# A change to a kernel

A Trainium2 kernel in Tile. Each change is traced through the code before it is run; then its result is given, and at the end why.

## The inputs

From the reference program:

~~~python
D_MODEL = 1024
BATCH = 1
SEQ = 1024
DEPTH = 1
CHUNK = 128
SG_HEADS = 8
SG_WIDTH = D_MODEL
SG_HEAD_DIM = SG_WIDTH // SG_HEADS
CV_WIDTH = D_MODEL
CV_K = 31
FFN_DIM = 2816
FFN_K = 3
EPS = 1e-6
IN_COLS = 2 * SG_WIDTH + 2 * CV_WIDTH + 2 * D_MODEL
kernel_name = "hybrid_gmlp_conformer_convffn_encoder"
_drawn_inputs = setup_inputs
def setup_inputs(seed: int = 0) -> dict:
    key = jax.random.key(seed)
    ks = jax.random.split(key, 20)
    f32 = jnp.float32
    L, D = DEPTH, D_MODEL
    def nrm(k, shape, scale):
        return jax.random.normal(k, shape, f32) * scale
    return {
        "x": jax.random.normal(ks[0], (BATCH, SEQ, D), f32),
        "norm1_g": 1.0 + nrm(ks[1], (L, D), 0.02),
        "w_in": nrm(ks[2], (L, D, IN_COLS), D ** -0.5),
        "sg_ln_g": 1.0 + nrm(ks[3], (L, SG_WIDTH), 0.02),
        "sg_ln_b": nrm(ks[4], (L, SG_WIDTH), 0.02),
        "sg_w": nrm(ks[5], (L, SG_HEADS, CHUNK, CHUNK), CHUNK ** -0.5),
        "sg_b": 1.0 + nrm(ks[6], (L, SG_HEADS, CHUNK), 0.1),
        "w_a_out": nrm(ks[7], (L, SG_WIDTH, D), SG_WIDTH ** -0.5),
        "cv_dw_w": nrm(ks[8], (L, CV_K, CV_WIDTH), CV_K ** -0.5),
        "cv_dw_b": nrm(ks[9], (L, CV_WIDTH), 0.02),
        "cv_ln_g": 1.0 + nrm(ks[10], (L, CV_WIDTH), 0.02),
        "cv_ln_b": nrm(ks[11], (L, CV_WIDTH), 0.02),
        "w_b_out": nrm(ks[12], (L, CV_WIDTH, D), CV_WIDTH ** -0.5),
        "w_o": nrm(ks[13], (L, D, D), D ** -0.5),
        "norm2_g": 1.0 + nrm(ks[14], (L, D), 0.02),
        "w_up": nrm(ks[15], (L, D, 2 * FFN_DIM), D ** -0.5),
        "ffn_dw_w": nrm(ks[16], (L, FFN_K, FFN_DIM), FFN_K ** -0.5),
        "ffn_dw_b": nrm(ks[17], (L, FFN_DIM), 0.02),
        "w_down": nrm(ks[18], (L, FFN_DIM, D), FFN_DIM ** -0.5),
        "final_g": 1.0 + nrm(ks[19], (D,), 0.02),
    }
def setup_inputs(seed=0):
    import zlib
    import numpy as np
    out = dict(_drawn_inputs(seed))
    spreads = {}
    factors = {'norm1_g': 3.482,
     'sg_ln_g': 8.0,
     'sg_ln_b': 8.0,
     'cv_dw_b': 18.937,
     'cv_ln_g': 62.352,
     'cv_ln_b': 64.0,
     'norm2_g': 12.288,
     'ffn_dw_b': 16.894,
     'final_g': 8.047,
     'sg_b': 3.819}
    for name, (base, spread) in spreads.items():
        noise = np.random.default_rng([zlib.crc32(name.encode()), seed]).standard_normal(out[name].shape)
        drawn = base * np.exp(spread * noise) if base else spread * noise
        out[name] = __import__('jax').numpy.asarray(drawn.astype(out[name].dtype))
    for name, factor in factors.items():
        out[name] = (out[name] * factor).astype(out[name].dtype)
    return out
~~~

## The kernel

This version passes the check below.

~~~python
from collections import deque
from contextlib import ExitStack
import concourse.bass as bass
import concourse.tile as tile
from concourse import mybir
from concourse.masks import make_identity
from concourse._compat import with_exitstack
F32 = mybir.dt.float32
F32R = mybir.dt.float32r
AF = mybir.ActivationFunctionType
ALU = mybir.AluOpType
PSUM = bass.MemoryType.PSUM
DRAM = bass.MemoryType.DRAM
P = 128
D = 1024
S = 1024
KT = 8
HALF = 512
NF = 22
TAPS = 31
PAD = 15
EPS = 1e-6
GROUPS = [list(range(0, 7)), list(range(7, 14)), list(range(14, 22))]
V_N1, V_CW, V_CB, V_CG, V_CBB = 0, 8, 256, 264, 272
V_N2, V_FG, V_FW, V_FB, V_SG, V_SB = 280, 288, 296, 362, 384, 392
NVEC = 400
STEP = 9.8
@with_exitstack
def encoder_block(ctx, tc, xT, w_in, w_v, w_a, w_b, w_o, w_up, w_down, sgT, sgb, vec, out):
    nc = tc.nc
    V, A, PE, SP = nc.vector, nc.scalar, nc.tensor, nc.sync
    ctx.enter_context(tc.manual_schedule(engines={mybir.EngineType.PE}))
    cp = ctx.enter_context(tc.tile_pool(name="cp", bufs=1))
    ap_ = ctx.enter_context(tc.tile_pool(name="ap", bufs=16))
    wp = ctx.enter_context(tc.tile_pool(name="wp", bufs=3))
    sp_ = ctx.enter_context(tc.tile_pool(name="sp", bufs=15))
    pp = ctx.enter_context(tc.tile_pool(name="pp", bufs=4, space=PSUM))
    dp = ctx.enter_context(tc.tile_pool(name="dp", bufs=1, space=DRAM))
    counter = [0]
    def nm(s):
        counter[0] += 1
        return f"{s}{counter[0]}"
    def abig(shape, dt=F32R):
        return ap_.tile(shape, dt, tag="a8", name=nm("a"))
    def sm(shape=(P, S), dt=F32):
        return sp_.tile(list(shape), dt, tag="s4", name=nm("s"))
    def bank2():
        return pp.tile([P, 2, HALF], F32, tag="ps", name=nm("ps"))
    vt = cp.tile([P, NVEC], F32, name="vt")
    ident = cp.tile([P, P], F32, name="ident")
    ones = cp.tile([P, P], F32, name="ones")
    eps = cp.tile([P, 1], F32, name="eps")
    csum = cp.tile([P, S], F32, name="csum")
    def vec_ap(base, i):
        return vt[:, base + i : base + i + 1]
    def split(dst_hi, dst_lo, src):
        A.copy(dst_hi, src)
        V.tensor_tensor(dst_lo, src, dst_hi.bitcast(F32), op=ALU.subtract)
    class Weights:
        def __init__(self):
            self.todo = deque()
            self.ready = deque()
        def add(self, src, shape, pool=None):
            self.todo.append((src, shape, pool))
        def fetch(self):
            if not self.todo:
                return
            src, shape, pool = self.todo.popleft()
            raw = sm(shape)
            SP.dma_start(raw, src)
            full = [shape[0], 2] + list(shape[1:])
            if pool is None:
                w = wp.tile(full, F32R, tag="w8", name=nm("w"))
            else:
                w = abig(full)
            split(w[:, 0], w[:, 1], raw)
            self.ready.append(w)
        def get(self, ahead=2):
            while len(self.ready) < ahead + 1 and self.todo:
                self.fetch()
            return self.ready.popleft()
    W = Weights()
    bg = deque()
    soon = deque()
    def pump(budget):
        while bg and budget > 0:
            cost, fn = bg.popleft()
            fn()
            budget -= cost
    def mm_half(ps, w, rhs, half, ks, first=True, last=True):
        n = len(ks)
        for i, k in enumerate(ks):
            for hw, hx in ((0, 0), (0, 1), (1, 0)):
                PE.matmul(
                    ps[:, half],
                    w[:, hw, k],
                    rhs(k, hx, half),
                    start=first and i == 0 and (hw, hx) == (0, 0),
                    stop=last and i == n - 1 and hw == 1,
                )
    def mm_both(ps, w, rhs, ks):
        n = len(ks)
        for i, k in enumerate(ks):
            if soon and i in (3, 7):
                soon.popleft()()
            for hw, hx in ((0, 0), (0, 1), (1, 0)):
                for half in range(2):
                    PE.matmul(
                        ps[:, half],
                        w[:, hw, k],
                        rhs(k, hx, half),
                        start=i == 0 and (hw, hx) == (0, 0),
                        stop=i == n - 1 and hw == 1,
                    )
    K8 = list(range(KT))
    def by_pair(tiles):
        return lambda k, h, half: tiles[half][k // 2][:, k % 2, h]
    def by_k(tiles):
        return lambda k, h, half: tiles[k][:, h, half * HALF : (half + 1) * HALF]
    def rstd_tok(ssum, dst):
        n = dst.shape[1]
        ps = bank2()
        for q in range(n):
            PE.matmul(ps[:, 0, q : q + 1], ssum[:, q * P : (q + 1) * P], ones[:, 0:1], start=True, stop=True)
        A.activation(dst, ps[:, 0, 0:n], AF.Sqrt, bias=eps, scale=1.0 / D)
        V.reciprocal(dst, dst)
    def rstd_bc(r):
        n = r.shape[1]
        ps = bank2()
        for q in range(n):
            PE.matmul(
                ps[:, q // 4, (q % 4) * P : (q % 4 + 1) * P],
                r[:, q : q + 1].to_broadcast([P, P]),
                ident,
                start=True,
                stop=True,
            )
        return ps.rearrange("p a b -> p (a b)")[:, 0 : n * P]
    def rtile(n):
        return cp.tile([P, n], F32, tag=f"r{n}", name=nm("r"), bufs=3)
    A.dma_start(vt, vec)
    make_identity(nc, ident)
    nc.gpsimd.memset(ones, 1.0)
    nc.gpsimd.memset(eps, EPS)
    WT = [P, KT, P]
    def win(kind, j):
        return w_in[{"u": 0, "a": 8, "g": 16, "ga": 24, "gb": 32}[kind] + j]
    order = [("a", 0), ("g", 0), ("a", 1), ("g", 1), ("a", 2), ("g", 2), ("a", 3), ("g", 3)]
    order += [("v", i) for i in range(8)]
    gates = [("ga", i) for i in range(8)] + [("gb", i) for i in range(8)]
    gi = iter(gates)
    for j in range(4, 8):
        order += [("a", j), ("g", j), next(gi), next(gi)]
    order += list(gi)
    order += [("u", i) for i in range(8)]
    for i, (kind, j) in enumerate(order):
        if kind == "v":
            W.add(w_v[j], [P, 2, HALF])
        else:
            W.add(win(kind, j), WT, "a" if i == 3 else None)
    for j in range(KT):
        W.add(w_a[j], WT)
    for j in range(KT):
        W.add(w_b[j], WT)
    for j in range(KT):
        W.add(w_o[j], WT, "a" if j >= 4 else None)
    for j in range(NF):
        W.add(w_up[j], WT)
        W.add(w_up[NF + j], WT)
        for g, ks in enumerate(GROUPS):
            if j == min(ks[-1] + 1, NF - 1):
                for jj in range(KT):
                    pool = "a" if g == 2 and jj >= 3 else None
                    W.add(w_down[jj, :, ks[0] : ks[-1] + 1], [P, len(ks), P], pool)
    NS = 3
    pss = [bank2() for _ in range(NS)]
    ws = []
    xs, xg = [], []
    ssum = csum
    for k in range(KT):
        if k < NS:
            W.fetch()
            ws.append(W.ready.popleft())
        x = sm()
        SP.dma_start(x, xT[k * P : (k + 1) * P])
        g = abig([P, 2, S])
        A.activation(g[:, 0], x, AF.Copy, scale=vec_ap(V_N1, k))
        V.scalar_tensor_tensor(
            g[:, 1], x, vec_ap(V_N1, k), g[:, 0].bitcast(F32), op0=ALU.mult, op1=ALU.subtract
        )
        xs.append(x)
        xg.append(g)
        q = sm()
        A.activation(q, x, AF.Square)
        if k == 0:
            V.tensor_copy(ssum, q)
        else:
            V.tensor_tensor(ssum, ssum, q, op=ALU.add)
    warm = rtile(1)
    A.activation(warm, eps, AF.Sqrt)
    W.fetch()
    x_rhs = lambda k, h, half: xg[k][:, h, half * HALF : (half + 1) * HALF]
    def start_mm(k, c):
        for hw, hx in ((0, 0), (0, 1), (1, 0)):
            for half in range(2):
                PE.matmul(
                    pss[c][:, half],
                    ws[c][:, hw, k],
                    x_rhs(k, hx, half),
                    start=k == 0 and (hw, hx) == (0, 0),
                    stop=k == KT - 1 and hw == 1,
                )
    rs = sm()
    r1 = rtile(8)
    nT = [None] * KT
    for k in range(KT):
        for c in range(NS):
            start_mm(k, c)
            if (k, c) == (4, 1):
                rstd_tok(ssum, r1)
            if (k, c) == (5, 0):
                A.copy(rs, rstd_bc(r1))
    for k in range(KT):
        V.scalar_tensor_tensor(xs[k], xs[k], vec_ap(V_N1, k), rs, op0=ALU.mult, op1=ALU.mult)
        n = abig([P, 2, S])
        split(n[:, 0], n[:, 1], xs[k])
        nT[k] = n
    n_rhs = by_k(nT)
    conv_d = dp.tile([KT, P, S], F32, name="conv_d")
    pend_a = {}
    def evac_a(ps, j, scale=None):
        t = sp_.tile([P, S + 2 * PAD], F32, tag="s4", name=nm("hb"))
        pend_a[j] = (ps, t)
        V.memset(t[:, 0:PAD], 0.0)
        V.memset(t[:, PAD + S :], 0.0)
        if scale is not None:
            V.tensor_tensor(t[:, PAD : PAD + S], ps.rearrange("p a b -> p (a b)"), scale, op=ALU.mult)
            pend_a[j] = (t[:, PAD : PAD + S], t)
    def evac_g(ps, j, scale=None):
        sg = sm()
        pg = ps.rearrange("p a b -> p (a b)")
        if scale is not None:
            V.tensor_tensor(sg, pg, scale, op=ALU.mult)
            pg = sg
        A.activation(sg, pg, AF.Sigmoid)
        psa, t = pend_a.pop(j)
        if scale is None and len(psa.shape) == 3:
            psa = psa.rearrange("p a b -> p (a b)")
        V.tensor_tensor(t[:, PAD : PAD + S], psa, sg, op=ALU.mult)
        box = {}
        def first():
            box[0], box[1] = sm(), sm()
            A.activation(box[0], t[:, 0:S], AF.Identity, bias=vec_ap(V_CB, j), scale=vec_ap(V_CW, j))
            A.activation(box[1], t[:, 1 : 1 + S], AF.Copy, scale=vec_ap(V_CW, 8 + j))
        def tap(k):
            def run():
                V.scalar_tensor_tensor(
                    box[k % 2], t[:, k : k + S], vec_ap(V_CW, k * 8 + j), box[k % 2], op0=ALU.mult, op1=ALU.add
                )
            return run
        def last():
            V.tensor_tensor(box[0], box[0], box[1], op=ALU.add)
            if j == 0:
                V.tensor_copy(csum, box[0])
            else:
                V.tensor_tensor(csum, csum, box[0], op=ALU.add)
            A.dma_start(conv_d[j], box[0])
        bg.append((0.0, first))
        for k in range(2, TAPS):
            bg.append((1.2, tap(k)))
        bg.append((2.3, last))
    cT = [None] * KT
    def conv_norm():
        mus = {}
        def mean():
            ps = bank2()
            for h in range(2):
                PE.matmul(ps[:, h], ones, csum[:, h * HALF : (h + 1) * HALF], start=True, stop=True)
            mu = sm()
            A.activation(mu, ps.rearrange("p a b -> p (a b)"), AF.Copy, scale=1.0 / D)
            mus["mu"] = mu
            bg.extend((2.3, dev(j)) for j in range(KT))
            bg.append((0.0, lambda: soon.append(var)))
        def load(j):
            mus[j] = sm()
            SP.dma_start(mus[j], conv_d[j])
        def add(j):
            q = mus.pop(("q", j))
            if j == 0:
                V.tensor_copy(csum, q)
            else:
                V.tensor_tensor(csum, csum, q, op=ALU.add)
        def dev(j):
            def run():
                if j == 0:
                    load(0)
                if j < KT - 1:
                    load(j + 1)
                t = mus.pop(j)
                V.tensor_tensor(t, t, mus["mu"], op=ALU.subtract)
                A.dma_start(conv_d[j], t)
                q = mus["q", j] = sm()
                A.activation(q, t, AF.Square)
                if j > 0:
                    add(j - 1)
                if j == KT - 1:
                    add(j)
            return run
        def var():
            mus["r"] = rtile(8)
            rstd_tok(csum, mus["r"])
            soon.append(var2)
        def var2():
            t = sm()
            A.copy(t, rstd_bc(mus["r"]))
            mus["r"] = t
            bg.extend((2.3, fin(j)) for j in range(KT))
        def low(j):
            c, t = mus.pop(("c", j))
            V.tensor_tensor(c[:, 1], t, c[:, 0].bitcast(F32), op=ALU.subtract)
            cT[j] = c
        def fin(j):
            def run():
                if j == 0:
                    load(0)
                if j < KT - 1:
                    load(j + 1)
                t = mus.pop(j)
                V.tensor_tensor(t, t, mus["r"], op=ALU.mult)
                A.activation(t, t, AF.Silu, bias=vec_ap(V_CBB, j), scale=vec_ap(V_CG, j))
                c = abig([P, 2, S])
                A.copy(c[:, 0], t)
                mus["c", j] = c, t
                if j > 0:
                    low(j - 1)
                if j == KT - 1:
                    low(j)
            return run
        soon.append(mean)
    v_d = dp.tile([S, D], F32, name="v_d")
    vst = cp.tile([P, KT, 2, 6], F32, name="vst")
    vmv = cp.tile([P, KT, 2], F32, name="vmv")
    vrs = cp.tile([P, KT], F32, name="vrs")
    vnb = cp.tile([P, KT], F32, name="vnb")
    amat = None
    sgHL = None
    mix_m = [None] * KT
    sg_raw = None
    def sg_setup():
        nonlocal amat, sgHL, sg_raw
        raw = sg_raw = sm([P, KT, P])
        SP.dma_start(raw, sgT)
        sgHL = abig([P, 2, KT, P])
        split(sgHL[:, 0], sgHL[:, 1], raw)
        amat = sm([P, KT, P])
        SP.dma_start(amat, sgb.partition_broadcast(P))
    def sg_bias():
        ps = bank2()
        for h in range(2):
            PE.matmul(ps[:, h], ones, sg_raw[:, 4 * h : 4 * h + 4], start=True, stop=True)
        pv = ps.rearrange("p a (b c) -> p (a b) c", c=P)
        for h in range(KT):
            V.scalar_tensor_tensor(
                amat[:, h], pv[:, h], vec_ap(V_SB, h), amat[:, h], op0=ALU.mult, op1=ALU.add
            )
    def v_block():
        for ch in range(2):
            pss = [bank2() for _ in range(4)]
            for kp in range(4):
                w = W.get()
                for m in range(KT):
                    for kk in range(2):
                        lt = nT[2 * kp + kk]
                        for hx, hw in ((0, 0), (0, 1), (1, 0)):
                            PE.matmul(
                                pss[m // 2][:, m % 2],
                                lt[:, hx, m * P : (m + 1) * P],
                                w[:, hw, kk],
                                start=kp == 0 and kk == 0 and (hx, hw) == (0, 0),
                                stop=kp == 3 and kk == 1 and hx == 1,
                            )
                    if kp == 3 and m % 2 == 1:
                        i = m // 2
                        t = sm([P, 2, HALF])
                        A.activation(t, pss[i], AF.Gelu_apprx_tanh)
                        for mm in range(2):
                            V.bn_stats(vst[:, 2 * i + mm, ch], t[:, mm])
                        A.dma_start(
                            v_d[2 * i * P : (2 * i + 2) * P, ch * HALF : (ch + 1) * HALF].rearrange(
                                "(m p) c -> p m c", p=P
                            ),
                            t,
                        )
                pump(STEP - (6.0 if kp == 3 else 1.2))
        for m in range(KT):
            V.bn_aggr(vmv[:, m], vst[:, m])
        A.activation(vrs, vmv[:, :, 1], AF.Sqrt, bias=eps)
        V.reciprocal(vrs, vrs)
        V.scalar_tensor_tensor(vnb, vmv[:, :, 0], -1.0, vrs, op0=ALU.mult, op1=ALU.mult)
    vhl = {}
    def mix_pre(m):
        t = sm()
        SP.dma_start(t, v_d[m * P : (m + 1) * P])
        A.activation(t, t, AF.Identity, bias=vnb[:, m : m + 1], scale=vrs[:, m : m + 1])
        vh = abig([P, 2, D])
        split(vh[:, 0], vh[:, 1], t)
        vhl[m] = vh
    def mix(m):
        if mix_m[0] is None:
            for i in range(3):
                pr = abig([P, 2, S], F32)
                mix_m[2 * i], mix_m[2 * i + 1] = pr[:, 0], pr[:, 1]
            mix_m[6], mix_m[7] = sm(), sm()
        vh = vhl.pop(m)
        ps = bank2()
        pv = ps.rearrange("p a (b c) -> p (a b) c", c=P)
        for h in range(KT):
            for hx, hw in ((0, 0), (0, 1), (1, 0)):
                PE.matmul(
                    pv[:, h], vh[:, hx, h * P : (h + 1) * P], sgHL[:, hw, h], start=(hx, hw) == (0, 0), stop=hx == 1
                )
        for h in range(KT):
            V.scalar_tensor_tensor(
                mix_m[h][:, m * P : (m + 1) * P], pv[:, h], vec_ap(V_SG, h), amat[:, h], op0=ALU.mult, op1=ALU.add
            )
    gate_d = {k: dp.tile([KT, P, S], F32, name=f"{k}_d") for k in ("ga", "gb")}
    def evac_gate(ps, kind, j):
        t = sm()
        A.activation(t, ps.rearrange("p a b -> p (a b)"), AF.Sigmoid)
        A.dma_start(gate_d[kind][j], t)
    sT = [None] * KT
    def evac_u(ps, j):
        t = sm()
        A.activation(t, ps.rearrange("p a b -> p (a b)"), AF.Gelu_apprx_tanh)
        V.tensor_tensor(t, t, mix_m[j], op=ALU.mult)
        s = abig([P, 2, S])
        split(s[:, 0], s[:, 1], t)
        sT[j] = s
    evac_a(pss[0], 0, rs)
    evac_g(pss[1], 0, rs)
    evac_a(pss[2], 1, rs)
    i = NS
    gate_n = 0
    while i < len(order):
        kind, j = order[i]
        if kind == "v":
            v_block()
            sg_bias()
            i += 8
            continue
        w = W.get()
        ps = bank2()
        mm_both(ps, w, n_rhs, K8)
        if kind == "a":
            evac_a(ps, j)
            cost = 1.2
        elif kind == "g":
            evac_g(ps, j)
            cost = 2.4
        elif kind in ("ga", "gb"):
            evac_gate(ps, kind, j)
            cost = 1.2
            if gate_n < 9:
                cost += 3.4
                if gate_n > 0:
                    mix(gate_n - 1)
                if gate_n < 8:
                    mix_pre(gate_n)
            gate_n += 1
        else:
            evac_u(ps, j)
            cost = 3.5
        if (kind, j) == ("a", 3):
            sg_setup()
        if (kind, j) == ("g", 7):
            bg.append((0.0, conv_norm))
        i += 1
        pump(STEP - cost)
    merged_d = dp.tile([KT, P, S], F32, name="merged_d")
    s_rhs, c_rhs = by_k(sT), by_k(cT)
    for j in range(KT):
        g = sm()
        SP.dma_start(g, gate_d["ga"][j])
        w = W.get()
        ps = bank2()
        mm_both(ps, w, s_rhs, K8)
        V.tensor_tensor(g, g, ps.rearrange("p a b -> p (a b)"), op=ALU.mult)
        A.dma_start(merged_d[j], g)
        pump(STEP - 2.4)
    while bg or soon:
        pump(1e9)
        if soon:
            soon.popleft()()
    mT = [None] * KT
    for j in range(KT):
        g = sm()
        SP.dma_start(g, gate_d["gb"][j])
        ma = sm()
        SP.dma_start(ma, merged_d[j])
        w = W.get()
        ps = bank2()
        mm_both(ps, w, c_rhs, K8)
        V.tensor_tensor(g, g, ps.rearrange("p a b -> p (a b)"), op=ALU.mult)
        V.tensor_tensor(g, g, ma, op=ALU.add)
        mg = abig([P, 2, S])
        split(mg[:, 0], mg[:, 1], g)
        mT[j] = mg
    m_rhs = by_k(mT)
    hT = [None] * KT
    n2 = [[None] * 4 for _ in range(2)]
    def evac_o(ps, j, half, ssum):
        cs = slice(half * HALF, (half + 1) * HALF)
        V.tensor_tensor(hT[j][:, cs], hT[j][:, cs], ps[:, half], op=ALU.add)
        q = sm([P, HALF])
        A.activation(q, hT[j][:, cs], AF.Square)
        if j == 0:
            V.tensor_copy(ssum, q)
        else:
            V.tensor_tensor(ssum, ssum, q, op=ALU.add)
    def norm2(half, r):
        cs = slice(half * HALF, (half + 1) * HALF)
        bc = rstd_bc(r)
        for kp in range(4):
            t = sm([P, 2, HALF])
            for kk in range(2):
                V.scalar_tensor_tensor(
                    t[:, kk], hT[2 * kp + kk][:, cs], vec_ap(V_N2, 2 * kp + kk), bc, op0=ALU.mult, op1=ALU.mult
                )
            n = abig([P, 2, 2, HALF])
            split(n[:, :, 0], n[:, :, 1], t)
            n2[half][kp] = n
    ssums = [csum[:, 0:HALF], csum[:, HALF:S]]
    for j in range(3):
        hT[j] = sm()
        SP.dma_start(hT[j], xT[j * P : (j + 1) * P])
        w = W.get()
        ps = bank2()
        mm_both(ps, w, m_rhs, K8)
        for half in range(2):
            evac_o(ps, j, half, ssums[half])
    tail = []
    for j in range(3, KT):
        hT[j] = sm()
        SP.dma_start(hT[j], xT[j * P : (j + 1) * P])
        w = W.get()
        ps = bank2()
        mm_half(ps, w, m_rhs, 0, K8)
        evac_o(ps, j, 0, ssums[0])
        tail.append((j, w))
    ra, rb = rtile(4), rtile(4)
    for j, w in tail:
        ps = bank2()
        mm_half(ps, w, m_rhs, 1, K8)
        evac_o(ps, j, 1, ssums[1])
        if j == 4:
            rstd_tok(ssums[0], ra)
        if j == 5:
            norm2(0, ra)
    n2_rhs = by_pair(n2)
    fT = {}
    def evac_up(pg, pv, j):
        g = pg.rearrange("p a b -> p (a b)")
        t = sm()
        A.activation(t, g, AF.Identity, bias=vec_ap(V_FB, j), scale=vec_ap(V_FW, NF + j))
        V.scalar_tensor_tensor(
            t[:, 1:S], g[:, 0 : S - 1], vec_ap(V_FW, j), t[:, 1:S], op0=ALU.mult, op1=ALU.add
        )
        V.scalar_tensor_tensor(
            t[:, 0 : S - 1], g[:, 1:S], vec_ap(V_FW, 2 * NF + j), t[:, 0 : S - 1], op0=ALU.mult, op1=ALU.add
        )
        A.activation(t, t, AF.Gelu_apprx_tanh)
        V.tensor_tensor(t, t, pv.rearrange("p a b -> p (a b)"), op=ALU.mult)
        f = abig([P, 2, S])
        split(f[:, 0], f[:, 1], t)
        fT[j] = f
    f_rhs = lambda k, h, half: fT[k][:, h, half * HALF : (half + 1) * HALF]
    def mm_down(ps, w, ks, half):
        n = len(ks)
        for i, k in enumerate(ks):
            for hw, hx in ((0, 0), (0, 1), (1, 0)):
                for hf in half:
                    PE.matmul(
                        ps[:, hf],
                        w[:, hw, i],
                        f_rhs(k, hx, hf),
                        start=i == 0 and (hw, hx) == (0, 0),
                        stop=i == n - 1 and hw == 1,
                    )
    def down(ks):
        for jj in range(KT):
            w = W.get()
            ps = bank2()
            mm_down(ps, w, ks, (0, 1))
            V.tensor_tensor(hT[jj], hT[jj], ps.rearrange("p a b -> p (a b)"), op=ALU.add)
    def up_full(j):
        wg = W.get()
        pg = bank2()
        mm_both(pg, wg, n2_rhs, K8)
        wv = W.get()
        pv = bank2()
        mm_both(pv, wv, n2_rhs, K8)
        evac_up(pg, pv, j)
    w0, w1, p0, p1 = W.get(), W.get(), bank2(), bank2()
    mm_half(p0, w0, n2_rhs, 0, K8)
    rstd_tok(ssums[1], rb)
    mm_half(p1, w1, n2_rhs, 0, K8)
    norm2(1, rb)
    w2, p2 = W.get(ahead=0), bank2()
    mm_half(p2, w2, n2_rhs, 0, K8)
    mm_half(p0, w0, n2_rhs, 1, K8)
    mm_half(p1, w1, n2_rhs, 1, K8)
    evac_up(p0, p1, 0)
    mm_half(p2, w2, n2_rhs, 1, K8)
    w3, p3 = W.get(), bank2()
    mm_both(p3, w3, n2_rhs, K8)
    evac_up(p2, p3, 1)
    for j in range(2, NF):
        up_full(j)
        for g in range(2):
            if j == GROUPS[g][-1] + 1:
                down(GROUPS[g])
    ks = GROUPS[2]
    pieces = [(0, 512), (512, 256), (768, 256)]
    ws = []
    def last_mm(p, jj):
        t0, n = pieces[p]
        if p == 0:
            ws.append(W.get())
        ps = bank2()
        pv = ps[:, 0, 0:n]
        for i, k in enumerate(ks):
            for hw, hx in ((0, 0), (0, 1), (1, 0)):
                PE.matmul(
                    pv,
                    ws[jj][:, hw, i],
                    fT[k][:, hx, t0 : t0 + n],
                    start=i == 0 and (hw, hx) == (0, 0),
                    stop=i == len(ks) - 1 and hw == 1,
                )
        h = hT[jj][:, t0 : t0 + n]
        V.tensor_tensor(h, h, pv, op=ALU.add)
        q = sm([P, n])
        A.activation(q, h, AF.Square)
        sc = csum[:, t0 : t0 + n]
        if jj == 0:
            V.tensor_copy(sc, q)
        else:
            V.tensor_tensor(sc, sc, q, op=ALU.add)
    rr = [rtile(n // P) for _, n in pieces]
    def final_a(p):
        t0, n = pieces[p]
        rstd_tok(csum[:, t0 : t0 + n], rr[p])
    def final_b(p):
        t0, n = pieces[p]
        bc = rstd_bc(rr[p])
        for jj in range(KT):
            h = hT[jj][:, t0 : t0 + n]
            V.scalar_tensor_tensor(h, h, vec_ap(V_FG, jj), bc, op0=ALU.mult, op1=ALU.mult)
            (SP if jj % 2 else A).dma_start(out[jj * P : (jj + 1) * P, t0 : t0 + n], h)
    for p in range(len(pieces)):
        for jj in range(KT):
            last_mm(p, jj)
            if p and jj == 1:
                final_a(p - 1)
            if p and jj == 3:
                final_b(p - 1)
    final_a(len(pieces) - 1)
    final_b(len(pieces) - 1)
def _layout(inputs):
    import numpy as np
    g = {k: np.asarray(v) for k, v in inputs.items()}
    def tiles(w):
        k, n = w.shape
        return np.ascontiguousarray(w.reshape(k // P, P, n // P, P).transpose(2, 1, 0, 3))
    def chan(v):
        v = v.reshape(-1, v.shape[-1] // P, P)
        return v.transpose(2, 0, 1).reshape(P, -1)
    w = g["w_in"][0]
    u, v, a, gg, ga, gb = (w[:, i * D : (i + 1) * D] for i in range(6))
    vec = np.concatenate(
        [
            chan(g["norm1_g"][0]), chan(g["cv_dw_w"][0]), chan(g["cv_dw_b"][0]), chan(g["cv_ln_g"][0]),
            chan(g["cv_ln_b"][0]), chan(g["norm2_g"][0]), chan(g["final_g"]), chan(g["ffn_dw_w"][0]),
            chan(g["ffn_dw_b"][0]), chan(g["sg_ln_g"][0]), chan(g["sg_ln_b"][0]),
        ],
        axis=1,
    )
    return {
        "xT": np.ascontiguousarray(g["x"][0].T),
        "w_in": np.concatenate([tiles(t) for t in (u, a, gg, ga, gb)]),
        "w_v": np.ascontiguousarray(v.reshape(4, 2, P, 2, HALF).transpose(3, 0, 2, 1, 4)).reshape(8, P, 2, HALF),
        "w_a": tiles(g["w_a_out"][0]),
        "w_b": tiles(g["w_b_out"][0]),
        "w_o": tiles(g["w_o"][0]),
        "w_up": tiles(g["w_up"][0]),
        "w_down": tiles(g["w_down"][0]),
        "sgT": np.ascontiguousarray(g["sg_w"][0].transpose(2, 0, 1)),
        "sgb": np.ascontiguousarray(g["sg_b"][0]),
        "vec": np.ascontiguousarray(vec),
    }
def kernel(**inputs):
    import numpy as np
    import concourse.bacc as bacc
    from concourse.bass_utils import run_bass_kernel_spmd
    nc = bacc.Bacc("TRN2", target_bir_lowering=False, num_devices=1, dynamic_dma_scratch_size=2048)
    arrays, args = {}, []
    for name, a in _layout(inputs).items():
        arrays[f"in_{name}"] = a
        args.append(nc.dram_tensor(f"in_{name}", a.shape, mybir.dt.from_np(a.dtype), kind="ExternalInput").ap())
    args.append(nc.dram_tensor("out_dram", (D, S), F32, kind="ExternalOutput").ap())
    with tile.TileContext(nc) as tc:
        encoder_block(tc, *args)
    r = run_bass_kernel_spmd(nc, [arrays], core_ids=[0])
    return np.ascontiguousarray(r.results[0]["out_dram"].T).reshape(1, S, D)
~~~

## The check

Each version is built for the chip and then run in the instruction-level simulator with its race detector on. The run must end, and the outputs must be finite and agree with the reference within bounds. A version can fail by a data race, a semaphore race, a deadlock, NaN or inf, wrong values, a read of memory that it has not written, or a refusal by the build. The simulator fills memory that was never written with NaN and refuses most reads of bytes that still belong to an earlier tile. Tile gives a tile its slot at its first write; tiles of one tag take their slots in the order in which the code first writes them, while other ready work may be reordered; a deadlock over slots is found when the kernel is built.

## Change 1, to the kernel above

~~~diff
--- before.py
+++ after.py
@@ -29,7 +29,7 @@
 def encoder_block(ctx, tc, xT, w_in, w_v, w_a, w_b, w_o, w_up, w_down, sgT, sgb, vec, out):
     nc = tc.nc
     V, A, PE, SP = nc.vector, nc.scalar, nc.tensor, nc.sync
-    ctx.enter_context(tc.manual_schedule(engines={mybir.EngineType.PE}))
+    ctx.enter_context(tc.manual_schedule(engines={V.engine, A.engine, PE.engine, SP.engine}))
     cp = ctx.enter_context(tc.tile_pool(name="cp", bufs=1))
     ap_ = ctx.enter_context(tc.tile_pool(name="ap", bufs=16))
     wp = ctx.enter_context(tc.tile_pool(name="wp", bufs=3))
@@ -59,26 +59,39 @@
     class Weights:
         def __init__(self):
             self.todo = deque()
+            self.raw = deque()
             self.ready = deque()
         def add(self, src, shape, pool=None):
             self.todo.append((src, shape, pool))
-        def fetch(self):
-            if not self.todo:
-                return
+        def issue(self, cuts=()):
             src, shape, pool = self.todo.popleft()
             raw = sm(shape)
-            SP.dma_start(raw, src)
+            edges = [0, *cuts, shape[1]]
+            for a, b in zip(edges, edges[1:]):
+                SP.dma_start(raw[:, a:b], src[:, a:b])
+            self.raw.append((raw, shape, pool))
+        def split(self, cuts=()):
+            raw, shape, pool = self.raw.popleft()
             full = [shape[0], 2] + list(shape[1:])
-            if pool is None:
-                w = wp.tile(full, F32R, tag="w8", name=nm("w"))
-            else:
-                w = abig(full)
-            split(w[:, 0], w[:, 1], raw)
+            w = wp.tile(full, F32R, tag="w8", name=nm("w")) if pool is None else abig(full)
+            edges = [0, *cuts, shape[1]]
+            for a, b in zip(edges, edges[1:]):
+                split(w[:, 0, a:b], w[:, 1, a:b], raw[:, a:b])
             self.ready.append(w)
-        def get(self, ahead=2):
-            while len(self.ready) < ahead + 1 and self.todo:
-                self.fetch()
-            return self.ready.popleft()
+            return w
+        def get(self, ahead=2, raws=1):
+            while (not self.ready) and (self.raw or self.todo):
+                if not self.raw:
+                    self.issue()
+                self.split()
+            w = self.ready.popleft()
+            while len(self.ready) < ahead and (self.raw or self.todo):
+                if not self.raw:
+                    self.issue()
+                self.split()
+            while len(self.raw) < raws and self.todo:
+                self.issue()
+            return w
     W = Weights()
     bg = deque()
     soon = deque()
@@ -179,16 +192,18 @@
     ssum = csum
     for k in range(KT):
         if k < NS:
-            W.fetch()
-            ws.append(W.ready.popleft())
+            W.issue()
         x = sm()
         SP.dma_start(x, xT[k * P : (k + 1) * P])
+        xs.append(x)
+        if k < NS:
+            ws.append(W.split())
+            W.ready.popleft()
         g = abig([P, 2, S])
         A.activation(g[:, 0], x, AF.Copy, scale=vec_ap(V_N1, k))
         V.scalar_tensor_tensor(
             g[:, 1], x, vec_ap(V_N1, k), g[:, 0].bitcast(F32), op0=ALU.mult, op1=ALU.subtract
         )
-        xs.append(x)
         xg.append(g)
         q = sm()
         A.activation(q, x, AF.Square)
@@ -198,7 +213,8 @@
             V.tensor_tensor(ssum, ssum, q, op=ALU.add)
     warm = rtile(1)
     A.activation(warm, eps, AF.Sqrt)
-    W.fetch()
+    W.issue()
+    W.split()
     x_rhs = lambda k, h, half: xg[k][:, h, half * HALF : (half + 1) * HALF]
     def start_mm(k, c):
         for hw, hx in ((0, 0), (0, 1), (1, 0)):
@@ -220,11 +236,13 @@
                 rstd_tok(ssum, r1)
             if (k, c) == (5, 0):
                 A.copy(rs, rstd_bc(r1))
-    for k in range(KT):
-        V.scalar_tensor_tensor(xs[k], xs[k], vec_ap(V_N1, k), rs, op0=ALU.mult, op1=ALU.mult)
-        n = abig([P, 2, S])
-        split(n[:, 0], n[:, 1], xs[k])
-        nT[k] = n
+    for k in range(KT + 1):
+        if k < KT:
+            V.scalar_tensor_tensor(xs[k], xs[k], vec_ap(V_N1, k), rs, op0=ALU.mult, op1=ALU.mult)
+            nT[k] = abig([P, 2, S])
+            A.copy(nT[k][:, 0], xs[k])
+        if k > 0:
+            V.tensor_tensor(nT[k - 1][:, 1], xs[k - 1], nT[k - 1][:, 0].bitcast(F32), op=ALU.subtract)
     n_rhs = by_k(nT)
     conv_d = dp.tile([KT, P, S], F32, name="conv_d")
     pend_a = {}
@@ -243,6 +261,7 @@
             V.tensor_tensor(sg, pg, scale, op=ALU.mult)
             pg = sg
         A.activation(sg, pg, AF.Sigmoid)
+        pump(1.2)
         psa, t = pend_a.pop(j)
         if scale is None and len(psa.shape) == 3:
             psa = psa.rearrange("p a b -> p (a b)")
@@ -270,6 +289,7 @@
             bg.append((1.2, tap(k)))
         bg.append((2.3, last))
     cT = [None] * KT
+    fins = []
     def conv_norm():
         mus = {}
         def mean():
@@ -314,7 +334,7 @@
             t = sm()
             A.copy(t, rstd_bc(mus["r"]))
             mus["r"] = t
-            bg.extend((2.3, fin(j)) for j in range(KT))
+            fins.extend((2.3, fin(j)) for j in range(KT))
         def low(j):
             c, t = mus.pop(("c", j))
             V.tensor_tensor(c[:, 1], t, c[:, 0].bitcast(F32), op=ALU.subtract)
@@ -398,9 +418,11 @@
         V.reciprocal(vrs, vrs)
         V.scalar_tensor_tensor(vnb, vmv[:, :, 0], -1.0, vrs, op0=ALU.mult, op1=ALU.mult)
     vhl = {}
+    def mix_load(m):
+        t = vhl[m] = sm()
+        SP.dma_start(t, v_d[m * P : (m + 1) * P])
     def mix_pre(m):
-        t = sm()
-        SP.dma_start(t, v_d[m * P : (m + 1) * P])
+        t = vhl[m]
         A.activation(t, t, AF.Identity, bias=vnb[:, m : m + 1], scale=vrs[:, m : m + 1])
         vh = abig([P, 2, D])
         split(vh[:, 0], vh[:, 1], t)
@@ -432,9 +454,12 @@
     def evac_u(ps, j):
         t = sm()
         A.activation(t, ps.rearrange("p a b -> p (a b)"), AF.Gelu_apprx_tanh)
+        pump(1.2)
         V.tensor_tensor(t, t, mix_m[j], op=ALU.mult)
         s = abig([P, 2, S])
-        split(s[:, 0], s[:, 1], t)
+        A.copy(s[:, 0], t)
+        pump(1.2)
+        V.tensor_tensor(s[:, 1], t, s[:, 0].bitcast(F32), op=ALU.subtract)
         sT[j] = s
     evac_a(pss[0], 0, rs)
     evac_g(pss[1], 0, rs)
@@ -449,6 +474,15 @@
             i += 8
             continue
         w = W.get()
+        mixing = kind in ("ga", "gb") and gate_n < 10
+        if mixing:
+            if gate_n < 8:
+                mix_load(gate_n)
+            if gate_n > 1:
+                mix(gate_n - 2)
+            if 0 < gate_n < 9:
+                mix_pre(gate_n - 1)
+            gate_n += 1
         ps = bank2()
         mm_both(ps, w, n_rhs, K8)
         if kind == "a":
@@ -460,13 +494,6 @@
         elif kind in ("ga", "gb"):
             evac_gate(ps, kind, j)
             cost = 1.2
-            if gate_n < 9:
-                cost += 3.4
-                if gate_n > 0:
-                    mix(gate_n - 1)
-                if gate_n < 8:
-                    mix_pre(gate_n)
-            gate_n += 1
         else:
             evac_u(ps, j)
             cost = 3.5
@@ -475,36 +502,55 @@
         if (kind, j) == ("g", 7):
             bg.append((0.0, conv_norm))
         i += 1
-        pump(STEP - cost)
+        pump(STEP - cost - (3.4 if mixing else 0.0))
     merged_d = dp.tile([KT, P, S], F32, name="merged_d")
     s_rhs, c_rhs = by_k(sT), by_k(cT)
+    def load(src):
+        t = sm()
+        SP.dma_start(t, src)
+        return t
+    g = load(gate_d["ga"][0])
+    store = None
     for j in range(KT):
-        g = sm()
-        SP.dma_start(g, gate_d["ga"][j])
         w = W.get()
+        nxt = load(gate_d["ga"][j + 1]) if j < KT - 1 else None
         ps = bank2()
         mm_both(ps, w, s_rhs, K8)
+        if store:
+            A.dma_start(*store)
         V.tensor_tensor(g, g, ps.rearrange("p a b -> p (a b)"), op=ALU.mult)
-        A.dma_start(merged_d[j], g)
+        store = merged_d[j], g
+        g = nxt
+        bg.extend(fins)
+        fins.clear()
         pump(STEP - 2.4)
-    while bg or soon:
+    A.dma_start(*store)
+    while bg or soon or fins:
+        bg.extend(fins)
+        fins.clear()
         pump(1e9)
         if soon:
             soon.popleft()()
     mT = [None] * KT
+    def low_m(j, t):
+        V.tensor_tensor(mT[j][:, 1], t, mT[j][:, 0].bitcast(F32), op=ALU.subtract)
+    g, ma = load(gate_d["gb"][0]), load(merged_d[0])
+    late = None
     for j in range(KT):
-        g = sm()
-        SP.dma_start(g, gate_d["gb"][j])
-        ma = sm()
-        SP.dma_start(ma, merged_d[j])
         w = W.get()
+        if j < KT - 1:
+            nxt = load(gate_d["gb"][j + 1]), load(merged_d[j + 1])
         ps = bank2()
         mm_both(ps, w, c_rhs, K8)
         V.tensor_tensor(g, g, ps.rearrange("p a b -> p (a b)"), op=ALU.mult)
         V.tensor_tensor(g, g, ma, op=ALU.add)
-        mg = abig([P, 2, S])
-        split(mg[:, 0], mg[:, 1], g)
-        mT[j] = mg
+        mT[j] = abig([P, 2, S])
+        A.copy(mT[j][:, 0], g)
+        if late:
+            low_m(*late)
+        late = j, g
+        g, ma = nxt
+    low_m(*late)
     m_rhs = by_k(mT)
     hT = [None] * KT
     n2 = [[None] * 4 for _ in range(2)]
@@ -520,15 +566,23 @@
     def norm2(half, r):
         cs = slice(half * HALF, (half + 1) * HALF)
         bc = rstd_bc(r)
-        for kp in range(4):
-            t = sm([P, 2, HALF])
-            for kk in range(2):
-                V.scalar_tensor_tensor(
-                    t[:, kk], hT[2 * kp + kk][:, cs], vec_ap(V_N2, 2 * kp + kk), bc, op0=ALU.mult, op1=ALU.mult
-                )
-            n = abig([P, 2, 2, HALF])
-            split(n[:, :, 0], n[:, :, 1], t)
-            n2[half][kp] = n
+        late = None
+        for kp in range(5):
+            new = None
+            if kp < 4:
+                t = sm([P, 2, HALF])
+                for kk in range(2):
+                    V.scalar_tensor_tensor(
+                        t[:, kk], hT[2 * kp + kk][:, cs], vec_ap(V_N2, 2 * kp + kk), bc, op0=ALU.mult, op1=ALU.mult
+                    )
+                n = abig([P, 2, 2, HALF])
+                A.copy(n[:, :, 0], t)
+                n2[half][kp] = n
+                new = n, t
+            if late:
+                n, t = late
+                V.tensor_tensor(n[:, :, 1], t, n[:, :, 0].bitcast(F32), op=ALU.subtract)
+            late = new
     ssums = [csum[:, 0:HALF], csum[:, HALF:S]]
     for j in range(3):
         hT[j] = sm()
~~~

### Trace

1. The diff in order.
 - `manual_schedule` goes from PE alone to V, A, PE and SP.
 - `Weights` is divided into `issue` (an `s4` raw tile and its DMA) and `split` (a `w8` or `a8` tile); `get` pops first, then refills `ready` to 2 and `raw` to 1.
 - The prologue uses `issue`/`split`, and `xs.append` moves up.
 - The nT loop delays the low part by one trip (`a8`).
 - `evac_g` and `evac_u` gain `pump(1.2)`; `fins` holds the `fin` closures back.
 - `mix_load`, `mix_pre` and `mix` are staggered over 10 gates (`s4`, `a8`, `ps`).
 - The merge loops prefetch `g` and `ma`, and delay the store and the low parts (`s4`, `a8`).
 - `norm2` delays its low part by one trip.
 - The line `w0, w1, p0, p1 = W.get(), W.get(), bank2(), bank2()` and what follows it are not in the diff.

2. What the first hunk means. Previously only PE kept code order; a slot-blocked ScalarE or VectorE instruction could be passed by other ready work. Now V, A and SP keep code order too. The Trainium skill's PSUM page describes the ScalarE and VectorE queues as strict FIFO, so a blocked head stops everything behind it. The rule to test: at each first write of a tile, the tiles of that tag with accesses still to come in code order must number fewer than `bufs`. Otherwise the writer can wait for something behind itself.

3. Name lookup in `Weights.split`: does `split(w[:, 0, a:b], ...)` call the method? A method body does not see class scope, so the name is the enclosing function `split(dst_hi, dst_lo, src)`. With `cuts=()`, edges are [0, shape[1]], for example [0, 8], and cover the whole tile. The operands are unchanged.

4. Prologue. `w8` takes weights 0, 1 and 2, three slots. Weight 3 has pool "a". `a8` holds 8 `xg` plus that one. `s4` holds 8 `xs`, one raw and one or two `q`, below 15. `nT` brings `a8` to 9 once `xg` has been read by `start_mm`, which precedes it in code. The last trip, k = 8, writes only the low part of nT[7]. This hunk fits.

5. Steady state of `get`. First call: pop weight 3, split 4 and 5, issue 6. Next call: pop 4, ready [5], split 6, issue 7. Live in `w8`: 4, 5, 6, exactly 3. The call after that pops 5 and splits 7; weight 4's matmuls stand earlier in code, so its slot comes free. The pattern holds wherever one weight is used completely before the next `get`, which includes `v_block`.

6. Gates. gate_n = 0: `mix_load(0)`. 1: load 1, pre 0. 2: load 2, mix 0, pre 1. 8: mix 6, pre 7. 9: mix 7. `vhl[m]` holds the raw tile, then `vh`, and `mix` pops it after `mix_pre` has replaced it. Each read has its writer.

7. u phase, `a8` with 16 slots: 8 nT, 3 mix pairs, growing sT. Pair 0 is last read in `evac_u(1)`, pair 1 in 3, pair 2 in 5. At sT[1]: 8+3+2 = 13. At sT[5]: 8+1+6 = 15. At sT[7]: at most 16. Holding `fins` until the merge loop keeps cT out of this stretch; later 8 sT and 8 cT make 16.

8. Merge loops. `g` for j+1 is loaded before j's product; the store of j is issued after the matmuls of j+1, and the last after the loop. `merged_d[7]` is stored before the second loop prefetches it. `nxt` at j = 7 is stale but unused. `low_m(*late)` after the loop writes mT[7]'s low part before `m_rhs` is used.

9. w_o phase. Pools: j = 0..3 in `w8`, j = 4..7 in "a". Weight w_o[3] is kept in `tail`. At the `get` for w_o[7], `ready` is left with w_up[0] and w_up[22], so `w8` holds w_o[3], w_up[0], w_up[22]: 3. The raw waiting is w_up[1]. The second tail loop finishes with w_o[3].

10. Next, `w0, w1, p0, p1 = W.get(), W.get(), ...`. First `get`: pop w0 = w_up[0], ready [w_up[22]]; `while len(self.ready) < ahead` with ahead = 2 splits w_up[1] into w_o[3]'s slot. `w8`: w_up[0], w_up[22], w_up[1]: full. It issues w_up[23]. Second `get`: pop w1 = w_up[22], ready [w_up[1]]; one short of 2, so it splits w_up[23]. Its pool is `None` (`W.add(w_up[NF + j], WT)`), so this is a fourth `w8` tile with `bufs=3`.

11. Can any of the three slots come free ahead of that `A.copy`? Its instruction precedes in code everything after the line.
 - w_up[0] is last read by `mm_half(p0, w0, n2_rhs, 1, K8)`.
 - w_up[22] is last read by `mm_half(p1, w1, n2_rhs, 1, K8)`.
 - w_up[1] is last read by `mm_half(p2, w2, n2_rhs, 1, K8)`.
 All three read `n2[1]`, which `norm2(1, rb)` fills with `A.copy(n[:, :, 0], t)`, after `rstd_tok(ssums[1], rb)` has issued `A.activation(..., AF.Sqrt, ...)`. Both are ScalarE instructions and stand behind the blocked copy in code order. So the copy waits for a slot, the slot for PE, PE for `n2[1]`, and `n2[1]` for ScalarE behind the copy. The cycle closes.

12. Did the earlier kernel have the same four tiles? Its two `get` calls also fetched w_up[23] with three live, but ScalarE was not held to code order, so the Sqrt and the `norm2(1)` copies could pass the waiting split. That freedom is what hunk 1 removes. `W.get(ahead=0)` for `w2` shows care about refilling here, but its call comes after the blocked one.

13. Remaining places. PSUM here: p0, p1, one bank pair for `rstd_tok` and then one for `rstd_bc`, then p2; 4 suffice in code order. `n2[0]` and `n2[1]` in `a8`: 8 mT, w_o weights and 4 at j = 5 stay within 16. Nothing read before writing was found. `V.engine` and its fellows are not defined in the printed lines.

14. Weighing. The `w8` cycle depends on no timing: four tiles, three slots, and every release behind the waiting instruction on its own engine. No race or wrong value was found before it. The forecast is that slot allocation cannot proceed at the split of w_up[23], and that a deadlock is reported when the kernel is built.

Verdict before the run: it deadlocks (chance of passing: 5 in 100).

### Result

The version deadlocked.

~~~text
DeadlockException: Deadlock detected!
Tile w477_5309 (needed by I-5310, InstTensorCopy from kernel.py::57) is waiting for a slot of tag 'w8' of pool 'wp' (bufs=3); all of that tag's slots are held by w444_5051, w449_5087, w475_5304.
If the tiles on a line above must be live at the same time, raise bufs= for their tag or give some of them another tag.
  line 765, in kernel: with tile.TileContext(nc) as tc:
~~~

## Trying a fix

Steps 10 and 11 found this: w477_5309 is likely the high/low tile of w_up[23], and holders w444_5051, w449_5087 and w475_5304 those of w_up[0], w_up[22] and w_up[1]. The second `W.get()` must leave `ready` at one until the three releases precede the next split.

~~~diff
--- before.py
+++ after.py
@@ -655,5 +655,5 @@
         mm_both(pv, wv, n2_rhs, K8)
         evac_up(pg, pv, j)
-    w0, w1, p0, p1 = W.get(), W.get(), bank2(), bank2()
+    w0, w1, p0, p1 = W.get(), W.get(ahead=1), bank2(), bank2()
     mm_half(p0, w0, n2_rhs, 0, K8)
     rstd_tok(ssums[1], rb)
~~~

The second `get` now pops w_up[22], keeps w_up[1] ready and leaves w_up[23] raw. `W.get(ahead=0)` takes w_up[1]. The `get` for `w3` splits w_up[23], w_up[2] and w_up[24] after all matmuls of the three holders. Later `w8` stays at three, and `a8` peaks at 16 in the up loop. The raw occupies one `s4` slot longer, beside eight hT and few temporaries. A value or race fault hidden by the build failure remains the main risk. Chance of passing: 88 in 100.

The patched version passed the check.

The run confirms that the patched version builds and passes, though it was not run on a chip. It cures the cycle and gives up the early split of w_up[23]; no other hunk was tested alone. In the try's cause, "must leave `ready` at one until the three releases" overstates it: `W.get(ahead=0)` empties `ready`, and the split of w_up[23] needs one free slot, not three.

## Why change 1 failed

The deciding rule is Tile's slot rule together with what the results before and after change 1 show of `manual_schedule`: an engine named in it keeps code order, so a copy waiting for a slot holds all its successors on that engine. The kernel before change 1 has the same line and the same four tiles but listed PE alone, so ScalarE work could pass the waiting copy.

On a chip. The build stops while the instructions are being ordered, so no program exists and nothing reaches a chip.

The trace in hindsight. The forecast was right, by the real cause. Steps 10 and 11 decided it. Step 7 miscounts by the rule of step 2: "At sT[1]: 8+3+2 = 13" should be 12, and "At sT[5]: 8+1+6 = 15" should be 14, because `V.tensor_tensor(t, t, mix_m[j], op=ALU.mult)` reads the pair for the last time before `s` is first written. Neither changes the outcome. Step 2 took the effect of `manual_schedule` from its name; the deadlock bears it out. The patched version passes with the other hunks as they were, so none of them holds a second fault that the check finds.

To carry over. When a change makes more engines keep code order under `manual_schedule`, recount at each tile's first write, those of a prefetching `get` included, the tiles of that tag with accesses still to come in code order. If they already fill `bufs`, check that at least one release depends neither on the new tile's first write nor on work behind that write on the same engine.
